# A change to a kernel

A Trainium2 kernel in Tile. Each change is traced through the code before it is run; then its result is given, and at the end why.

## The inputs

From the reference program:

~~~python
D_MODEL = 1024
BATCH = 1
SEQ = 512
DEPTH = 2
N_MIXERS = 2
N_CONV = (DEPTH + 1) // 2
N_ATTN = DEPTH // 2
CONV_WIDTH = 31
N_HEADS = 8
HEAD_DIM = D_MODEL // (2 * N_HEADS)
V_DIM = 2 * HEAD_DIM
Q_BLOCK = 128
NUM_BUCKETS = 32
MAX_EXACT = NUM_BUCKETS // 2
MAX_DISTANCE = 128
D_FF = int(math.ceil(8 * D_MODEL / 3 / 256) * 256)
PLE_DIM = 256
EPS = 1e-6
kernel_name = "hybrid_conformer_diffattn_trunk"
_drawn_inputs = setup_inputs
def setup_inputs(seed: int = 0) -> dict:
    key = jax.random.key(seed)
    ks = iter(jax.random.split(key, 64))
    f32 = jnp.float32
    def nrm(shape, scale):
        return jax.random.normal(next(ks), shape, f32) * scale
    def gain(shape):
        return 1.0 + nrm(shape, 0.05)
    D = D_MODEL
    return {
        "x": nrm((BATCH, SEQ, D), 1.0),
        "p": nrm((DEPTH, BATCH, SEQ, PLE_DIM), 1.0),
        "conv_norm_g": gain((N_CONV, D)),
        "conv_w_pw1": nrm((N_CONV, D, 2 * D), D ** -0.5),
        "conv_b_pw1": nrm((N_CONV, 2 * D), 0.02),
        "conv_dw_w": nrm((N_CONV, CONV_WIDTH, D), CONV_WIDTH ** -0.5),
        "conv_dw_b": nrm((N_CONV, D), 0.02),
        "conv_ln_g": gain((N_CONV, D)),
        "conv_ln_b": nrm((N_CONV, D), 0.02),
        "conv_w_pw2": nrm((N_CONV, D, D), D ** -0.5),
        "conv_b_pw2": nrm((N_CONV, D), 0.02),
        "attn_norm_g": gain((N_ATTN, D)),
        "attn_w_qkv": nrm((N_ATTN, D, 3 * D), D ** -0.5),
        "attn_q_norm_g": gain((N_ATTN, HEAD_DIM)),
        "attn_k_norm_g": gain((N_ATTN, HEAD_DIM)),
        "attn_lambda_q1": nrm((N_ATTN, HEAD_DIM), 0.1),
        "attn_lambda_k1": nrm((N_ATTN, HEAD_DIM), 0.1),
        "attn_lambda_q2": nrm((N_ATTN, HEAD_DIM), 0.1),
        "attn_lambda_k2": nrm((N_ATTN, HEAD_DIM), 0.1),
        "attn_sub_norm_g": gain((N_ATTN, V_DIM)),
        "attn_w_o": nrm((N_ATTN, D, D), D ** -0.5),
        "rel_bias": nrm((NUM_BUCKETS, N_HEADS), 0.5),
        "ffn_norm_g": gain((DEPTH, D)),
        "ffn_w_gate": nrm((DEPTH, D, D_FF), D ** -0.5),
        "ffn_w_up": nrm((DEPTH, D, D_FF), D ** -0.5),
        "ffn_w_down": nrm((DEPTH, D_FF, D), D_FF ** -0.5),
        "ple_norm_g": gain((DEPTH, D)),
        "ple_w_gate": nrm((DEPTH, D, D), D ** -0.5),
        "ple_w_proj": nrm((DEPTH, PLE_DIM, D), PLE_DIM ** -0.5),
    }
def setup_inputs(seed=0):
    import zlib
    import numpy as np
    out = dict(_drawn_inputs(seed))
    spreads = {}
    factors = {'conv_b_pw1': 3.077,
     'conv_ln_b': 3.371,
     'attn_q_norm_g': 3.123,
     'attn_k_norm_g': 3.233,
     'attn_lambda_k1': 2.939,
     'attn_lambda_k2': 4.573,
     'attn_sub_norm_g': 2.749,
     'ple_norm_g': 5.69}
    for name, (base, spread) in spreads.items():
        noise = np.random.default_rng([zlib.crc32(name.encode()), seed]).standard_normal(out[name].shape)
        drawn = base * np.exp(spread * noise) if base else spread * noise
        out[name] = __import__('jax').numpy.asarray(drawn.astype(out[name].dtype))
    for name, factor in factors.items():
        out[name] = (out[name] * factor).astype(out[name].dtype)
    return out
~~~

## The kernel

This version passes the check below.

~~~python
import math
from functools import partial
from contextlib import ExitStack
import numpy as np
import concourse.bass as bass
import concourse.tile as tile
from concourse import mybir
from concourse._compat import with_exitstack
from concourse.masks import make_identity
F32 = mybir.dt.float32
F32R = mybir.dt.float32r
AF = mybir.ActivationFunctionType
ALU = mybir.AluOpType
AX = mybir.AxisListType
PSUM = bass.MemoryType.PSUM
DRAM = bass.MemoryType.DRAM
P = 128
S = 512
D = 1024
NC = D // P
NH = 8
DH = 64
KW = 31
DFF = 2816
FC = DFF // P
PARTS = [(0, 8), (8, 8), (16, 6)]
EPS = 1e-6
LAMBDA_INIT = 0.8 - 0.6 * math.exp(-0.3 * 1)
NEG = -1.0e30
RW = 640
VEC = {}
_at = 0
for _n, _c in (
    ("conv_g", 8), ("b_pw1", 16), ("dw_b", 8), ("ln_g", 8), ("ln_b", 8), ("b_pw2", 8),
    ("attn_g", 8), ("ffn_g0", 8), ("ffn_g1", 8), ("ple_g0", 8), ("ple_g1", 8),
    ("sub_g", 1), ("q_g", 1), ("k_g", 1), ("dw_w", 8 * KW),
):
    VEC[_n] = (_at, _c)
    _at += _c
NV = _at
N_PW1, N_PROJ, N_PW2, N_PLE, N_V, N_QK, N_WO = 16, 2, 8, 8, 8, 16, 8
N_FFN = sum(2 * n + NC for _, n in PARTS)
SHIFT = 2
PE_TAPS = (0, 5, 5, 6, 6, 7, 10, 18)
POOL_TAPS = (12, 11, 11, 11, 11, 11, 10, 5)
@with_exitstack
def trunk(ctx, tc, xT, pT, wts, vec, rel, onehot, lamv, out):
    nc = tc.nc
    V, A, G, T = nc.vector, nc.scalar, nc.gpsimd, nc.tensor
    pool = ctx.enter_context(tc.tile_pool(name="sb", bufs=1))
    psum = ctx.enter_context(tc.tile_pool(name="ps", bufs=1, space=PSUM))
    dram = ctx.enter_context(tc.tile_pool(name="dr", bufs=1, space=DRAM))
    uid = [0]
    def sb(shape, tag, bufs, dt=F32):
        uid[0] += 1
        return pool.tile(shape, dt, tag=tag, name=f"{tag}_{uid[0]}", bufs=bufs)
    def ps(tag, bufs, shape=(P, S)):
        uid[0] += 1
        return psum.tile(list(shape), F32, tag=tag, name=f"{tag}_{uid[0]}", bufs=bufs)
    mm = lambda: ps("mm", 4)
    sc = lambda: ps("sc", 2)
    tp = lambda: ps("tp", 2)
    wk = lambda dt=F32, shape=(P, S): sb(list(shape), "wk", 4, dt)
    big = lambda dt=F32, shape=(P, S): sb(list(shape), "big", 5, dt)
    f = lambda ap: ap.bitcast(F32)
    vt = sb([P, NV], "vec", 1)
    NVA = VEC["dw_w"][0]
    nc.scalar.dma_start(vt[:, :NVA], vec[:, :NVA])
    def col(name, i=0):
        a, _ = VEC[name]
        return vt[:, a + i : a + i + 1]
    ident = sb([P, P], "ident", 1)
    make_identity(nc, ident)
    ones = sb([P, P], "ones", 1)
    V.memset(ones, 1.0)
    mhalf = sb([P, 8], "mhalf", 1)
    V.memset(mhalf, -0.5)
    wnext = [0]
    def weight(n=1024, pieces=1, between=()):
        i = wnext[0]
        wnext[0] += 1
        raw = sb([P, 1024], "wraw", 2)
        hi = sb([P, 1024], "whi", 4, F32R)
        lo = sb([P, 1024], "wlo", 4, F32R)
        for k in range(pieces):
            cut = slice(k * n // pieces, (k + 1) * n // pieces)
            nc.sync.dma_start(raw[:, cut], wts[i, :, cut])
            if k < len(between):
                between[k]()
            A.copy(hi[:, cut], raw[:, cut])
            V.tensor_tensor(lo[:, cut], raw[:, cut], f(hi[:, cut]), ALU.subtract)
        return hi, lo
    def mm3(acc, a, b, first, last):
        (ah, al), (bh, bl) = a, b
        T.matmul(acc, al, bh, start=first, stop=False)
        T.matmul(acc, ah, bl, start=False, stop=False)
        return T.matmul(acc, ah, bh, start=False, stop=last)
    def wpart(w, k):
        return tuple(t[:, k * P : (k + 1) * P] for t in w)
    def both(t):
        return t[0], t[1]
    h = [sb([P, S], f"h{c}", 1) for c in range(NC)]
    def split_scaled(src, scale, hi, lo):
        A.activation(hi, src, AF.Copy, scale=scale)
        V.scalar_tensor_tensor(lo, src, scale, f(hi), ALU.mult, ALU.subtract)
    class Norm:
        def __init__(self, g, acc_engine=None):
            self.g, self.u, self.acc = g, [], sb([P, S], "acc", 1)
            self.eng = acc_engine or G
        def chunk(self, c):
            hi = sb([P, S], f"A{2 * c}", 1, F32R)
            lo = sb([P, S], f"A{2 * c + 1}", 1, F32R)
            split_scaled(h[c], col(self.g, c), hi, lo)
            self.u.append((hi, lo))
            if c == 0:
                A.activation(self.acc, h[c], AF.Square)
            else:
                sq = wk()
                A.activation(sq, h[c], AF.Square)
                self.eng.tensor_tensor(self.acc, self.acc, sq, ALU.add)
        def columns(self):
            t = tp()
            for b in range(4):
                T.matmul(t[:, b : b + 1], self.acc[:, b * P : (b + 1) * P], ones[:, 0:1], start=True, stop=True)
            return rsqrt_cols(t[:, 0:4], 4, 1.0 / D)
        def rows(self):
            r = sb([P, S], "rb", 1)
            A.copy(r, to_rows(self.columns()))
            return r
    def rsqrt_cols(src, n, inv):
        v = sb([P, 8], "v8", 2)
        V.tensor_scalar(v[:, :n], src, inv, EPS, ALU.mult, ALU.add)
        r = sb([P, 8], "r8", 2)
        G.tensor_tensor(r[:, :n], v[:, :n], mhalf[:, :n], ALU.pow)
        return r[:, :n]
    def to_rows(r):
        dg = wk()
        V.tensor_tensor(
            dg.rearrange("p (b t) -> p b t", b=4),
            ident.unsqueeze(1).to_broadcast([P, 4, P]),
            r.unsqueeze(2).to_broadcast([P, 4, P]),
            ALU.mult,
        )
        t = tp()
        T.matmul(t, ones, dg, start=True, stop=True)
        return t
    norm = Norm("conv_g")
    def load(c):
        return lambda: nc.sync.dma_start(h[c], xT[c])
    w0 = weight(pieces=2, between=(load(0),))
    norm.chunk(0)
    w1 = weight(pieces=2, between=(load(1), load(2)))
    pairs = [(w1, w0)]
    for c in range(3, NC):
        load(c)()
    nc.sync.dma_start(vt[:, NVA:], vec[:, NVA:])
    for c in range(1, NC):
        norm.chunk(c)
    NPE = max(PE_TAPS)
    dwh = sb([P, NC, NPE], "dwh", 1, F32R)
    dwl = sb([P, NC, NPE], "dwl", 1, F32R)
    dww = vt[:, VEC["dw_w"][0] : VEC["dw_w"][0] + NC * KW].rearrange("p (c j) -> p c j", c=NC)[:, :, 0:NPE]
    A.copy(dwh, dww)
    V.tensor_tensor(dwl, dww, f(dwh), ALU.subtract)
    def pfeatures(layer):
        raw = sb([P, 1024], "wraw", 2)
        nc.sync.dma_start(raw, pT[layer])
        hi, lo = sb([P, 1024], "C1", 2, F32R), sb([P, 1024], "C2", 2, F32R)
        A.copy(hi, raw)
        V.tensor_tensor(lo, raw, f(hi), ALU.subtract)
        return hi, lo
    def project(ph, m, w, o, step=lambda: None):
        acc = mm()
        for k in range(2):
            mm3(
                acc,
                wpart(w, 2 * (m % 4) + k),
                tuple(t[:, k * S : (k + 1) * S] for t in ph),
                k == 0,
                k == 1,
            )
            step()
        A.copy(o, acc)
        return o
    y = []
    PAD = KW - 1
    ups = {}
    accs = {}
    dgs = [0]
    parts = {}
    last_tap = [None]
    rb = None
    def half(w):
        acc = mm()
        for k in range(NC):
            mm3(acc, wpart(w, k), norm.u[k], k == 0, k == NC - 1)
        return acc
    def wt(c, j):
        return col("dw_w", c * KW + j)
    def pe_taps(c):
        acc = accs[c] = sc()
        if not PE_TAPS[c]:
            return
        uh, ul = parts[c]
        for j in range(PE_TAPS[c]):
            if j % 2 == 0:
                dg = sb([P, 4, P], f"D{dgs[0] % 8}", 1, F32R)
                dgs[0] += 1
            dh, dl = dg[:, j % 2 * 2], dg[:, j % 2 * 2 + 1]
            A.activation(dh, ident, AF.Copy, scale=f(dwh[:, c, j : j + 1]))
            A.activation(dl, ident, AF.Copy, scale=f(dwl[:, c, j : j + 1]))
            last_tap[0] = mm3(
                acc, (dh, dl), (uh[:, j : j + S], ul[:, j : j + S]),
                j == 0, j == PE_TAPS[c] - 1 and c < SHIFT,
            )
        if c >= SHIFT:
            T.matmul(acc, one1, shift[0], start=False, stop=False)
            last_tap[0] = T.matmul(acc, one1, shift[1], start=False, stop=True)
    def other_taps(c):
        up, acc = ups[c], accs[c]
        tap = lambda j: up[:, j : j + S]
        a, b = PE_TAPS[c], PE_TAPS[c] + POOL_TAPS[c]
        pacc = wk()
        for j in range(a, b):
            if j == a:
                A.activation(pacc, tap(j), AF.Identity, scale=wt(c, j), bias=col("dw_b", c))
            else:
                pr = sb([P, S], f"C{2 + j % 2}", 2)
                A.activation(pr, tap(j), AF.Copy, scale=wt(c, j))
                G.tensor_tensor(pacc, pacc, pr, ALU.add)
        if not a:
            V.tensor_scalar(acc, tap(b), wt(c, b), None, ALU.mult)
            b += 1
        for j in range(b, KW):
            V.scalar_tensor_tensor(acc, tap(j), wt(c, j), acc, ALU.mult, ALU.add)
        yc = sb([P, S], f"B{c}", 1)
        V.tensor_tensor(yc, acc, pacc, ALU.add)
        y.append(yc)
    one1 = sb([1, P], "one1", 1, F32R)
    A.copy(one1, ones[0:1, :])
    shift = sb([1, S], "bias", 2, F32R), sb([1, S], "bias", 2, F32R)
    sums = {}
    def moments(c):
        if c == 0:
            t = sums["first"] = tp()
            T.matmul(t, ones, y[0], start=True, stop=True)
            A.activation(shift[0], t[0:1, :], AF.Copy, scale=-1.0 / P)
            V.scalar_tensor_tensor(shift[1], t[0:1, :], -1.0 / P, f(shift[0]), ALU.mult, ALU.subtract)
        if c < SHIFT:
            V.scalar_tensor_tensor(y[c], sums["first"], -1.0 / P, y[c], ALU.mult, ALU.add)
        if c < SHIFT - 1:
            return
        for i in range(SHIFT) if c == SHIFT - 1 else (c,):
            if i == 0:
                sums["sq"] = tp()
            if i == 1:
                sums["mean"] = tp()
            sq = wk()
            A.activation(sq, y[i], AF.Square)
            if i > 0:
                T.matmul(sums["mean"], ones, y[i], start=(i == 1), stop=(i == NC - 1))
            T.matmul(sums["sq"], ones, sq, start=(i == 0), stop=(i == NC - 1))
    for c in range(NC):
        wa, wg = pairs[c]
        if c == 0:
            pg, pa = half(wg), half(wa)
            rb = norm.rows()
        if c + 1 < NC:
            pairs.append((weight(), weight())[::-1])
        if c > 0:
            pg = half(wg)
            pe_taps(c - 1)
            pa = half(wa)
        tg, ta = big(), big()
        V.tensor_tensor(tg, pg, rb, ALU.mult)
        A.activation(tg, tg, AF.Sigmoid, bias=col("b_pw1", 8 + c))
        V.tensor_tensor(ta, pa, rb, ALU.mult)
        up = ups[c] = sb([P, S + PAD], f"C{c % 2}", 2)
        G.memset(up[:, :PAD], 0.0)
        V.scalar_tensor_tensor(up[:, PAD:], ta, col("b_pw1", c), tg, ALU.add, ALU.mult)
        if PE_TAPS[c]:
            parts[c] = sb([P, S + PAD], "wth", 2, F32R), sb([P, S + PAD], "wtl", 2, F32R)
            A.copy(parts[c][0], up)
            V.tensor_tensor(parts[c][1], up, f(parts[c][0]), ALU.subtract)
        if c > 0:
            other_taps(c - 1)
        if c > 1:
            with tc.issue_after(last_tap[0].ins):
                moments(c - 2)
    pe_taps(NC - 1)
    with tc.issue_after(last_tap[0].ins):
        moments(NC - 2)
    other_taps(NC - 1)
    moments(NC - 1)
    vs = sb([P, 8], "v8", 2)
    junk = wk()
    for at, t in ((4, sums["mean"]), (0, sums["sq"])):
        for b in range(4):
            last_sum = V.tensor_tensor_reduce(
                out=junk[:, b * P : (b + 1) * P], in0=t[:, b * P : (b + 1) * P], in1=ident,
                scale=1.0 / D, scalar=0.0, op0=ALU.mult, op1=ALU.add, accum_out=vs[:, at + b : at + b + 1],
            )
    V.tensor_tensor(vs[:, 4:8], vs[:, 4:8], vs[:, 4:8], ALU.mult)
    V.tensor_tensor(vs[:, 0:4], vs[:, 0:4], vs[:, 4:8], ALU.subtract)
    lrow = to_rows(rsqrt_cols(vs[:, 0:4], 4, 1.0))
    with tc.issue_after(last_sum.ins):
        for c in range(NC):
            V.scalar_tensor_tensor(y[c], sums["mean"], -1.0 / D, y[c], ALU.mult, ALU.add)
    pp = []
    ph = pfeatures(0)
    for m in range(NC):
        if m % 4 == 0:
            w = weight()
        with tc.issue_after(last_tap[0].ins):
            pp.append(project(ph, m, w, sb([P, S], f"D{m}", 1)))
    z = []
    for c in range(NC):
        V.tensor_tensor(y[c], y[c], lrow, ALU.mult)
        A.activation(y[c], y[c], AF.Silu, scale=col("ln_g", c), bias=col("ln_b", c))
        hi = sb([P, S], f"A{2 * c}", 1, F32R)
        lo = sb([P, S], f"A{2 * c + 1}", 1, F32R)
        A.copy(hi, y[c])
        V.tensor_tensor(lo, y[c], f(hi), ALU.subtract)
        z.append((hi, lo))
    def linear(n_in, src, consume, group0=1, before=None, after=None):
        m = 0
        while m < NC:
            g = group0 if m == 0 else 1
            ws = [weight(n_in * P) for _ in range(g)]
            accs = [mm() for _ in range(g)]
            for k in range(n_in):
                if before:
                    before(k)
                for w_, a_ in zip(ws, accs):
                    mm3(a_, wpart(w_, k), src[k], k == 0, k == n_in - 1)
                    if after:
                        after()
            for i in range(g):
                consume(m + i, accs[i])
            m += g
    norm = Norm("ffn_g0")
    def add_conv(m, acc):
        V.scalar_tensor_tensor(h[m], acc, col("b_pw2", m), h[m], ALU.add, ALU.add)
        norm.chunk(m)
    linear(NC, z, add_conv, 3)
    def ffn(norm, after):
        rb = None
        for at, (f0, n) in enumerate(PARTS):
            hid = []
            for i in range(n):
                wg, wu = weight(), weight()
                pg, pu = mm(), mm()
                for k in range(NC):
                    mm3(pg, wpart(wg, k), norm.u[k], k == 0, k == NC - 1)
                for k in range(NC):
                    mm3(pu, wpart(wu, k), norm.u[k], k == 0, k == NC - 1)
                if rb is None:
                    rb = norm.rows()
                tg, tu = big(), big()
                V.tensor_tensor(tg, pg, rb, ALU.mult)
                A.activation(tg, tg, AF.Silu)
                V.tensor_tensor(tu, pu, rb, ALU.mult)
                V.tensor_tensor(tu, tu, tg, ALU.mult)
                hl = sb([P, 2, S], f"B{i}", 1, F32R)
                A.copy(hl[:, 0], tu)
                V.tensor_tensor(hl[:, 1], tu, f(hl[:, 0]), ALU.subtract)
                hid.append((hl[:, 0], hl[:, 1]))
            def add(m, acc):
                V.tensor_tensor(h[m], acc, h[m], ALU.add)
                if at == len(PARTS) - 1:
                    after.chunk(m)
            linear(n, hid, add, 2)
    def ple(norm, pp, after):
        rb = []
        def gate(m, acc):
            if not rb:
                rb.append(norm.rows())
            t = big()
            V.tensor_tensor(t, acc, rb[0], ALU.mult)
            A.activation(t, t, AF.Sigmoid)
            V.tensor_tensor(t, t, pp[m], ALU.mult)
            V.tensor_tensor(h[m], h[m], t, ALU.add)
            after(m)
        linear(NC, norm.u, gate)
    n2 = Norm("ple_g0")
    ffn(norm, n2)
    norm = Norm("attn_g")
    ple(n2, pp, norm.chunk)
    rl = sb([33, NH], "rl", 1)
    V.memset(rl, 1.0)
    nc.scalar.dma_start(rl[0:32, :], rel)
    oh = sb([33, RW], "C0", 2)
    nc.scalar.dma_start(oh, onehot)
    brow = sb([NH, RW], "C1", 2)
    for k in range(2):
        t = tp()
        T.matmul(t[0:NH, 0 : RW // 2], rl, oh[:, k * (RW // 2) : (k + 1) * (RW // 2)], start=True, stop=True)
        V.tensor_copy(brow[:, k * (RW // 2) : (k + 1) * (RW // 2)], t[0:NH, 0 : RW // 2])
    scr = dram.tile([NH, RW], F32, tag="scr", name="scr")
    nc.scalar.dma_start(scr, brow)
    def bias(hd):
        b = sb([P, S], "bias", 2)
        nc.scalar.dma_start(b, bass.AP(scr.tensor, scr.offset + hd * RW, [[1, P], [1, S]]))
        return b
    lv = wk(F32, (P, 4, DH))
    nc.scalar.dma_start(lv, bass.AP(lamv.tensor, lamv.offset, [[0, P], [DH, 4], [1, DH]]))
    V.tensor_tensor(lv[:, 0:2], lv[:, 0:2], lv[:, 2:4], ALU.mult)
    lam = sb([P, 4], "lam", 1)
    V.tensor_reduce(out=lam[:, 0:2], in_=lv[:, 0:2], op=ALU.add, axis=AX.X)
    A.activation(lam[:, 0:2], lam[:, 0:2], AF.Exp)
    V.tensor_tensor(lam[:, 2:3], lam[:, 1:2], lam[:, 0:1], ALU.subtract)
    V.tensor_scalar(lam[:, 3:4], lam[:, 2:3], -LAMBDA_INIT, None, ALU.add)
    mlam = lam[:, 3:4]
    gains = sb([P, 2], "gains", 1)
    V.tensor_scalar(gains[:, 0:1], col("q_g"), float(DH) ** -0.5, None, ALU.mult)
    V.tensor_scalar(gains[:, 1:2], col("sub_g"), 1.0 - LAMBDA_INIT, None, ALU.mult)
    u = norm.u
    rcol = [None]
    def slab():
        ws = [weight() for _ in range(4)]
        return [
            tuple(t[:, j * S : (j + 1) * S] for t in ws[k])
            for k in range(4)
            for j in range(2)
        ]
    def tokens(ws, tb, between=()):
        acc = mm()
        for k in range(NC):
            a = tuple(t[:, tb * P : (tb + 1) * P] for t in u[k])
            mm3(acc, a, ws[k], k == 0, k == NC - 1)
            if k < len(between) and between[k]:
                between[k]()
        if rcol[0] is None:
            r = sb([P, 4], "rcol", 1)
            V.tensor_copy(r, norm.columns())
            rcol[0] = r
        return acc, rcol[0][:, tb : tb + 1]
    val = {}
    for s in range(2):
        ws = slab()
        for tb in range(4):
            acc, r = tokens(ws, tb)
            vt_ = sb([P, 4, 2, P], f"B{4 * s + tb}", 1, F32R)
            a3 = acc.rearrange("p (h d) -> p h d", h=4)
            A.activation(vt_[:, :, 0, :], a3, AF.Copy, scale=r)
            V.scalar_tensor_tensor(vt_[:, :, 1, :], a3, r, f(vt_[:, :, 0, :]), ALU.mult, ALU.subtract)
            for i in range(4):
                val[4 * s + i, tb] = vt_[:, i].rearrange("p a d -> p (a d)")
    qk = {}
    def unit(pair, ws, tb, between):
        if tb == 0:
            qk[pair] = [sb([P, 2, S], f"C{i}", 2, F32R) for i in range(4)]
        acc, r = tokens(ws, tb, between)
        q = big()
        A.activation(q, acc, AF.Copy, scale=r)
        sq = wk()
        G.tensor_tensor(sq, q, q, ALU.mult)
        ss = sb([P, 8], "v8", 2)
        V.tensor_reduce(out=ss, in_=sq.rearrange("p (g d) -> p g d", g=8), op=ALU.add, axis=AX.X)
        rs = rsqrt_cols(ss, 8, 1.0 / DH)
        q3 = q.rearrange("p (g d) -> p g d", g=8)
        G.tensor_tensor(q3, q3, rs.unsqueeze(2).to_broadcast([P, 8, DH]), ALU.mult)
        return pair, tb, q
    def unit_end(pair, tb, q):
        qh, ql, kh, kl = qk[pair]
        t = tp()
        for i in range(4):
            T.transpose(t[:, i * P : (i + 1) * P], q[:, i * P : (i + 1) * P], ident)
        t4 = t.rearrange("p (h c t) -> p h c t", h=2, c=2)
        for c, g, hi, lo in ((0, gains[:, 0:1], qh, ql), (1, col("k_g"), kh, kl)):
            cut = slice(tb * P, (tb + 1) * P)
            A.activation(hi[:, :, cut], t4[:, :, c], AF.Copy, scale=g)
            V.scalar_tensor_tensor(lo[:, :, cut], t4[:, :, c], g, f(hi[:, :, cut]), ALU.mult, ALU.subtract)
    biases = {}
    state = {}
    def stage_s(hd, qb):
        if qb == 0:
            biases[hd] = bias(hd)
        b = biases[hd]
        n = (qb + 1) * P
        brev = bass.AP(b.tensor, b.offset + (S - 1) - (S - n), [list(b.ap[0]), [-1, n]])
        qh, ql, kh, kl = qk[hd // 2]
        i = hd % 2
        es, st = [], sb([P, 8], "st", 4)
        for c in range(2):
            rows = slice(c * DH, (c + 1) * DH)
            cut = slice(qb * P, (qb + 1) * P)
            acc = sc()
            mm3(
                acc[:, :n],
                (qh[rows, i, cut], ql[rows, i, cut]),
                (kh[rows, i, 0:n], kl[rows, i, 0:n]),
                True, True,
            )
            e = big()
            V.tensor_tensor_reduce(
                out=e[:, :n], in0=acc[:, :n], in1=brev, scale=-1.0, scalar=3.0e38,
                op0=ALU.add, op1=ALU.min, accum_out=st[:, c : c + 1],
            )
            A.activation(e[:, :n], e[:, :n], AF.Exp, scale=-1.0, bias=st[:, c : c + 1], accum_out=st[:, 2 + c : 3 + c])
            es.append(e)
        V.reciprocal(st[:, 4:6], st[:, 2:4])
        V.tensor_tensor(st[:, 6:7], st[:, 5:6], mlam, ALU.mult)
        V.tensor_scalar(es[1][:, :n], es[1][:, :n], st[:, 6:7], None, ALU.mult)
        V.scalar_tensor_tensor(es[0][:, :n], es[0][:, :n], st[:, 4:5], es[1][:, :n], ALU.mult, ALU.add)
        state[hd, qb] = es[0]
    def stage_t(hd, qb):
        w_ = state[hd, qb]
        n = (qb + 1) * P
        t = tp()
        for k in range(qb + 1):
            T.transpose(t[:, k * P : (k + 1) * P], w_[:, k * P : (k + 1) * P], ident)
        hi, lo = sb([P, S], "wth", 2, F32R), sb([P, S], "wtl", 2, F32R)
        A.copy(hi[:, :n], t[:, :n])
        V.tensor_tensor(lo[:, :n], t[:, :n], f(hi[:, :n]), ALU.subtract)
        state[hd, qb] = hi, lo
    oacc = {}
    osb = {}
    def stage_a(hd, qb):
        if qb % 2 == 0:
            oacc[hd, qb // 2] = mm()
        o = oacc[hd, qb // 2][:, (qb % 2) * 2 * P : (qb % 2 + 1) * 2 * P]
        hi, lo = state[hd, qb]
        for k in range(qb + 1):
            cut = slice(k * P, (k + 1) * P)
            T.matmul(o, hi[:, cut], val[hd, k], start=(k == 0), stop=False)
            T.matmul(o[:, 0:P], lo[:, cut], val[hd, k][:, 0:P], start=False, stop=(k == qb))
        if qb % 2 == 1:
            if qb == 1:
                osb[hd] = sb([P, S], f"D{hd}", 1)
            half = osb[hd][:, (qb // 2) * 2 * P : (qb // 2 + 1) * 2 * P].rearrange("p (a d) -> p a d", a=2)
            t4 = oacc[hd, qb // 2].rearrange("p (a c d) -> p a c d", a=2, c=2)
            A.copy(half, t4[:, :, 1])
            V.tensor_tensor(half, t4[:, :, 0], half, ALU.add)
        if qb == 3:
            o_ = osb[hd]
            sq = wk()
            A.activation(sq, o_, AF.Square)
            ss = sb([P, 8], "v8", 2)
            V.tensor_reduce(out=ss[:, 0:4], in_=sq.rearrange("p (g d) -> p g d", g=4), op=ALU.add, axis=AX.X)
            rs = rsqrt_cols(ss[:, 0:4], 4, 1.0 / P)
            o3 = o_.rearrange("p (g d) -> p g d", g=4)
            G.tensor_tensor(o3, o3, rs.unsqueeze(2).to_broadcast([P, 4, P]), ALU.mult)
    ot = {}
    def stage_o(hd):
        t = tp()
        for i in range(4):
            T.transpose(t[:, i * P : (i + 1) * P], osb[hd][:, i * P : (i + 1) * P], ident)
        hi = sb([P, S], f"A{2 * hd}", 1, F32R)
        lo = sb([P, S], f"A{2 * hd + 1}", 1, F32R)
        split_scaled(t, gains[:, 1:2], hi, lo)
        ot[hd] = (hi, lo)
    todo = [(hd, qb) for hd in range(NH) for qb in range(4)]
    stages = []
    for n in range(len(todo) + 3):
        for stage, at in ((stage_s, n), (stage_t, n - 2), (stage_a, n - 3)):
            if 0 <= at < len(todo):
                stages.append((n, partial(stage, *todo[at])))
    def take(n):
        got, stages[:n] = [s for _, s in stages[:n]], []
        return got
    waiting = None
    for pair in range(4):
        ws = slab()
        for tb in range(4):
            between = take(6) if 4 * pair + tb > 4 else [None] * 6
            if waiting:
                between.append(partial(unit_end, *waiting))
            waiting = unit(pair, ws, tb, between)
    unit_end(*waiting)
    done = [0]
    def step():
        if stages:
            n, s = stages.pop(0)
            s()
        else:
            n = 99
        while done[0] < NH and (n - 6) // 4 > done[0]:
            stage_o(done[0])
            done[0] += 1
    ph = pfeatures(1)
    pp = []
    for m in range(NC):
        if m % 4 == 0:
            w = weight()
        step()
        if m < 4:
            o = sb([P, S], f"D{m}", 1)
        elif m % 2 == 0:
            o2 = sb([P, 2, S], "C0" if m == 4 else "C3", 2)
            o = o2[:, 0]
        else:
            o = o2[:, 1]
        pp.append(project(ph, m, w, o, step))
    def heads_until(k):
        while done[0] <= k:
            step()
    norm = Norm("ffn_g1")
    def add_attn(m, acc):
        V.tensor_tensor(h[m], acc, h[m], ALU.add)
        norm.chunk(m)
    linear(NC, ot, add_attn, 2, heads_until, step)
    n2 = Norm("ple_g1")
    ffn(norm, n2)
    def store(m):
        nc.sync.dma_start(out[m], h[m])
    ple(n2, pp, store)
def _stationary(w):
    k, n = w.shape
    return w.reshape(k // P, P, n // P, P).transpose(2, 1, 0, 3).reshape(n // P, P, k)
def _moving(w):
    return w.reshape(4, 2, P, S).transpose(0, 2, 1, 3).reshape(4, P, 2 * S)
def _onehot():
    i = np.arange(RW)
    n = i - (P - 1)
    m = np.maximum(n, 1).astype(np.float32)
    large = 16 + (np.log(m / np.float32(16)) / np.float32(math.log(8)) * np.float32(16)).astype(np.int32)
    b = np.where(n < 16, np.maximum(n, 0), np.minimum(large, 31))
    oh = np.zeros((33, RW), np.float32)
    keep = n >= 0
    oh[b[keep], i[keep]] = 1.0
    oh[32, ~keep] = NEG
    return oh
def _layout(a):
    def pad(t):
        return np.concatenate([t, np.zeros(t.shape[:2] + (1024 - t.shape[2],), t.dtype)], 2) if t.shape[2] < 1024 else t
    tiles = []
    pw1 = _stationary(a["conv_w_pw1"][0])
    for c in range(NC):
        tiles += [pw1[8 + c], pw1[c]]
    def proj(i):
        t = _stationary(a["ple_w_proj"][i])
        return [t[4 * j : 4 * j + 4].transpose(1, 0, 2).reshape(P, 1024) for j in range(2)]
    def ffn(i):
        g, u = _stationary(a["ffn_w_gate"][i]), _stationary(a["ffn_w_up"][i])
        r = []
        for f0, n in PARTS:
            for c in range(f0, f0 + n):
                r += [g[c], u[c]]
            r += list(pad(_stationary(a["ffn_w_down"][i][f0 * P : (f0 + n) * P])))
        return r
    tiles += proj(0)
    tiles += list(_stationary(a["conv_w_pw2"][0]))
    tiles += ffn(0)
    tiles += list(_stationary(a["ple_w_gate"][0]))
    qkv = a["attn_w_qkv"][0]
    for s in range(2):
        tiles += list(_moving(qkv[:, 2 * D + s * S : 2 * D + (s + 1) * S]))
    for pr in range(4):
        cols = []
        for hd in (2 * pr, 2 * pr + 1):
            cols += [qkv[:, hd * P : (hd + 1) * P], qkv[:, D + hd * P : D + (hd + 1) * P]]
        tiles += list(_moving(np.concatenate(cols, 1)))
    tiles += proj(1)
    tiles += list(_stationary(a["attn_w_o"][0]))
    tiles += ffn(1)
    tiles += list(_stationary(a["ple_w_gate"][1]))
    def chunks(v):
        return v.reshape(-1, P).T
    vecs = {
        "conv_g": a["conv_norm_g"][0], "b_pw1": a["conv_b_pw1"][0], "dw_b": a["conv_dw_b"][0],
        "ln_g": a["conv_ln_g"][0], "ln_b": a["conv_ln_b"][0], "b_pw2": a["conv_b_pw2"][0],
        "attn_g": a["attn_norm_g"][0], "ffn_g0": a["ffn_norm_g"][0], "ffn_g1": a["ffn_norm_g"][1],
        "ple_g0": a["ple_norm_g"][0], "ple_g1": a["ple_norm_g"][1], "sub_g": a["attn_sub_norm_g"][0],
        "q_g": np.tile(a["attn_q_norm_g"][0], 2), "k_g": np.tile(a["attn_k_norm_g"][0], 2),
    }
    cols = [chunks(vecs[n]) for n in VEC if n != "dw_w"]
    cols.append(a["conv_dw_w"][0].T.reshape(NC, P, KW).transpose(1, 0, 2).reshape(P, NC * KW))
    return {
        "xT": a["x"][0].T.reshape(NC, P, S),
        "pT": a["p"][:, 0].transpose(0, 2, 1).reshape(2, 2, P, S).transpose(0, 2, 1, 3).reshape(2, P, 2 * S),
        "wts": np.stack(tiles),
        "vec": np.concatenate(cols, 1),
        "rel": a["rel_bias"],
        "onehot": _onehot(),
        "lamv": np.stack([a[f"attn_lambda_{n}"][0] for n in ("q1", "q2", "k1", "k2")]),
    }
def kernel(**inputs):
    import concourse.bacc as bacc
    from concourse.bass_utils import run_bass_kernel_spmd
    arrays = {k: np.ascontiguousarray(v) for k, v in _layout({k: np.asarray(v) for k, v in inputs.items()}).items()}
    nc = bacc.Bacc("TRN2", target_bir_lowering=False, num_devices=1)
    ins = {
        k: nc.dram_tensor(f"in_{k}", v.shape, mybir.dt.from_np(v.dtype), kind="ExternalInput").ap()
        for k, v in arrays.items()
    }
    out = nc.dram_tensor("out_t", (NC, P, S), F32, kind="ExternalOutput").ap()
    with tile.TileContext(nc, schedule_with_timeline_sim=True) as tc:
        trunk(tc, *ins.values(), out)
    r = run_bass_kernel_spmd(nc, [{f"in_{k}": v for k, v in arrays.items()}], core_ids=[0])
    got = np.asarray(r.results[0]["out_t"])
    return np.ascontiguousarray(got.reshape(D, S).T)[None]
~~~

## The check

Each version is built for the chip and then run in the instruction-level simulator with its race detector on. The run must end, and the outputs must be finite and agree with the reference within bounds. A version can fail by a data race, a semaphore race, a deadlock, NaN or inf, wrong values, a read of memory that it has not written, or a refusal by the build. The simulator fills memory that was never written with NaN and refuses most reads of bytes that still belong to an earlier tile. Tile gives a tile its slot at its first write; tiles of one tag take their slots in the order in which the code first writes them, while other ready work may be reordered; a deadlock over slots is found when the kernel is built. The race detector takes semaphore waits and drains, with what follows from them, as order. Queue order serves between TensorE's matmuls and transposes, except in the row-tile case below; on another engine it does not order a compute instruction's write after an earlier compute instruction's read, whatever the distance. It also counts as data races, when nothing orders them, two engines on one PSUM bank and 32-partition quadrant, reads included; two matmuls from different row tiles of one tiling mode into one bank and quadrant; and two Pool instructions in which different Q7 cores both read or both write the same 16 partitions, the cores being counted from each operand's start partition. A wait on an engine's compute instruction covers its earlier compute instructions. Most reads of SBUF or PSUM bytes last written under another tensor's name are refused, padding included.

## Change 1, to the kernel above

~~~diff
--- before.py
+++ after.py
@@ -127,9 +127,10 @@
             r = sb([P, S], "rb", 1)
             A.copy(r, to_rows(self.columns()))
             return r
+    last_v = [None]
     def rsqrt_cols(src, n, inv):
         v = sb([P, 8], "v8", 2)
-        V.tensor_scalar(v[:, :n], src, inv, EPS, ALU.mult, ALU.add)
+        last_v[0] = V.tensor_scalar(v[:, :n], src, inv, EPS, ALU.mult, ALU.add)
         r = sb([P, 8], "r8", 2)
         G.tensor_tensor(r[:, :n], v[:, :n], mhalf[:, :n], ALU.pow)
         return r[:, :n]
@@ -284,11 +285,12 @@
             V.tensor_tensor(parts[c][1], up, f(parts[c][0]), ALU.subtract)
         if c > 0:
             other_taps(c - 1)
-        if c > 1:
+        if c > 2:
             with tc.issue_after(last_tap[0].ins):
-                moments(c - 2)
+                moments(c - 3)
     pe_taps(NC - 1)
     with tc.issue_after(last_tap[0].ins):
+        moments(NC - 3)
         moments(NC - 2)
     other_taps(NC - 1)
     moments(NC - 1)
@@ -296,14 +298,14 @@
     junk = wk()
     for at, t in ((4, sums["mean"]), (0, sums["sq"])):
         for b in range(4):
-            last_sum = V.tensor_tensor_reduce(
+            V.tensor_tensor_reduce(
                 out=junk[:, b * P : (b + 1) * P], in0=t[:, b * P : (b + 1) * P], in1=ident,
                 scale=1.0 / D, scalar=0.0, op0=ALU.mult, op1=ALU.add, accum_out=vs[:, at + b : at + b + 1],
             )
     V.tensor_tensor(vs[:, 4:8], vs[:, 4:8], vs[:, 4:8], ALU.mult)
     V.tensor_tensor(vs[:, 0:4], vs[:, 0:4], vs[:, 4:8], ALU.subtract)
     lrow = to_rows(rsqrt_cols(vs[:, 0:4], 4, 1.0))
-    with tc.issue_after(last_sum.ins):
+    with tc.issue_after(last_v[0].ins):
         for c in range(NC):
             V.scalar_tensor_tensor(y[c], sums["mean"], -1.0 / D, y[c], ALU.mult, ALU.add)
     pp = []
@@ -314,14 +316,15 @@
         with tc.issue_after(last_tap[0].ins):
             pp.append(project(ph, m, w, sb([P, S], f"D{m}", 1)))
     z = []
-    for c in range(NC):
-        V.tensor_tensor(y[c], y[c], lrow, ALU.mult)
-        A.activation(y[c], y[c], AF.Silu, scale=col("ln_g", c), bias=col("ln_b", c))
-        hi = sb([P, S], f"A{2 * c}", 1, F32R)
-        lo = sb([P, S], f"A{2 * c + 1}", 1, F32R)
-        A.copy(hi, y[c])
-        V.tensor_tensor(lo, y[c], f(hi), ALU.subtract)
-        z.append((hi, lo))
+    with tc.manual_schedule(engines={V.engine, A.engine}):
+        for c in range(NC + 2):
+            if c < NC:
+                V.tensor_tensor(y[c], y[c], lrow, ALU.mult)
+                A.activation(y[c], y[c], AF.Silu, scale=col("ln_g", c), bias=col("ln_b", c))
+                z.append((sb([P, S], f"A{2 * c}", 1, F32R), sb([P, S], f"A{2 * c + 1}", 1, F32R)))
+                A.copy(z[c][0], y[c])
+            if c >= 2:
+                V.tensor_tensor(z[c - 2][1], y[c - 2], f(z[c - 2][0]), ALU.subtract)
     def linear(n_in, src, consume, group0=1, before=None, after=None):
         m = 0
         while m < NC:
@@ -342,7 +345,8 @@
     def add_conv(m, acc):
         V.scalar_tensor_tensor(h[m], acc, col("b_pw2", m), h[m], ALU.add, ALU.add)
         norm.chunk(m)
-    linear(NC, z, add_conv, 3)
+    with tc.issue_after(last_v[0].ins):
+        linear(NC, z, add_conv, 3)
     def ffn(norm, after):
         rb = None
         for at, (f0, n) in enumerate(PARTS):
~~~

### Trace

1. Hunks in order.
 - `rsqrt_cols`: the Vector `tensor_scalar` into `v8` is recorded in `last_v[0]`. Same operands.
 - Main loop: `if c > 1: moments(c - 2)` becomes `if c > 2: moments(c - 3)`. After the loop `moments(NC - 3)` is added before `moments(NC - 2)`. Touches PSUM tag `tp` (`first`, `sq`, `mean`), `y` in tags `B0..B7`, tag `wk`, and the two `shift` tiles of tag `bias`.
 - Statistics: `last_sum` is dropped, and the `y` mean subtraction now queues behind `last_v[0]`.
 - Normalise loop: runs NC + 2 trips inside `tc.manual_schedule` for Vector and Scalar. The `lo` subtract moves two chunks later. Tags `A0..A15`.
 - `linear(NC, z, add_conv, 3)` is wrapped in `issue_after(last_v[0].ins)`.

2. `rsqrt_cols`. `last_v[0] = V.tensor_scalar(v[:, :n], src, inv, EPS, ALU.mult, ALU.add)` computes the same thing. `rows()` during chunk 0 sets it first, and the call inside `lrow = to_rows(rsqrt_cols(vs[:, 0:4], 4, 1.0))` sets it again. The value is therefore never None at either `issue_after`; that `lrow` line closes the question.

3. Main loop: are all chunks covered exactly once? At c = 3 comes `moments(0)`, at c = 4 `moments(1)`, at c = 7 `moments(4)`. After the loop come `moments(5)`, `moments(6)`, then after `other_taps(7)`, `moments(7)`. That is 0 to 7 once each. The `start`/`stop` flags at i = 0, i = 1 and i = 7 stay with their chunks, so the count closes.

4. Does each `moments(c)` have its `y[c]`? `y.append(yc)` happens in `other_taps(c - 1)` at trip c. At c = 3 the list holds y[0], y[1], y[2], and `moments(0)` reads y[0]. `moments(5)` after the loop reads y[5], appended at c = 6. `moments(6)` reads y[6], appended at c = 7. This direction only gained slack.

5. The opposite direction: what does `moments` write that others read? `moments(0)` holds the only writes of the shift tiles:
 `A.activation(shift[0], t[0:1, :], AF.Copy, scale=-1.0 / P)` and `V.scalar_tensor_tensor(shift[1], ...)`.
 The line `shift = sb([1, S], "bias", 2, F32R), sb(...)` only names the tiles and writes no bytes. The readers are in `pe_taps`:
 `if c >= SHIFT: T.matmul(acc, one1, shift[0], start=False, stop=False)` and the same with `shift[1]`, `stop=True`. SHIFT is 2, so the first reader is `pe_taps(2)`.

6. Running the trips in the old code:
 - c = 1: `pe_taps(0)` returns early because PE_TAPS[0] is 0; `other_taps(0)` follows.
 - c = 2: `pe_taps(1)` has 1 < SHIFT, so no shift read; `other_taps(1)`; then `moments(0)` writes shift.
 - c = 3: `pe_taps(2)` reads shift. Write came first.

7. The same trips in the new code:
 - c = 2: `pe_taps(1)`, `other_taps(1)`, and `if c > 2` is false, so there is no `moments`.
 - c = 3: `pg = half(wg)`, then `pe_taps(2)`. PE_TAPS[2] is 5, so there is no early return. Five taps of `mm3` are issued with `stop` false because `c < SHIFT` is false, then the two matmuls read `shift[0]` and `shift[1]`. Only afterwards, following `other_taps(2)`, does `moments(0)` write them.
 The reads of chunk 2 are therefore emitted ahead of the only writes of those tiles.

8. Could the scheduler place `moments(0)` earlier and rescue the read? Dependencies follow the order of the code: the matmul comes first, so the later activation is a write after a read and must wait for it. The block also carries `issue_after(last_tap[0].ins)`, and `last_tap[0]` at that point is exactly the second shift matmul of chunk 2. The `ones` by y[0] matmul that feeds shift is on TensorE, so it is queued behind that reader. No legal order puts the write first.

9. Could the bytes have been filled under another name? Tag `bias` has two slots, and its other users are `b = sb([P, S], "bias", 2)` in `bias(hd)`, which run in the attention phase much later. At c = 3 no tile of the tag has had a first write, so the shift tiles have no slot given by a write and nothing valid to read. `one1`, the other operand, is written by `A.copy(one1, ones[0:1, :])`, so only shift is at fault.

10. If the read were let through to memory, it would be the simulator's NaN fill accumulated into the `sc` bank of chunk 2. The refused unwritten read comes earlier than any NaN seen in an output. A cycle over slots is less likely: the reader waits on no writer, because none precedes it.

11. PSUM `tp`, two slots: `first`, then `sq`, then `mean`. At `moments(1)` both y[0] and y[1] are shifted by `first` before `tp()` is called for `sq` and `mean`. `mean` takes the slot of `first` once its two Vector readers are done. Between c = 3 and c = 4 no other `tp` tile is allotted, since `norm.rows()` ran at c = 0. No trouble from the delay here.

12. Mean subtraction behind `last_v[0]`: the `tensor_scalar` depends on `vs`, which depends on the reduces of `mean` and `sq`. The subtractions read `mean` and y, and nothing on the path to `last_v[0]` reads the subtracted y. `to_rows` then takes a `tp` slot, that of `sq`, freed by its reduces. No cycle.

13. Normalise loop, c = 0 to 9. At c = 0, 1 only the front half runs. At c = 2, `z[0][1]` is written from y[0] and `z[0][0]`; at c = 8, 9, chunks 6 and 7. `z[c]` is appended before `A.copy(z[c][0], ...)`, so the indices hold. Each `A` tag has one buffer; the previous holders are `norm.u`, last read by `half(wa)` at c = 7, before this loop. How `manual_schedule` works inside is not printed, but within the block each engine's operands come from lines above.

14. `linear` behind `last_v[0]`: the edge is only for Vector instructions, which come after that instruction in the code anyway. No backward edge arises.

15. Weighing. The certain fault, on every schedule, is that `pe_taps(2)` at c = 3 reads `shift[0]` and `shift[1]` before `moments(0)`, their only writer, in the same trip. NaN on the way or a build refusal are only other guises of it. The forecast is a read of memory never written.

Verdict before the run: it reads memory that it has not written, or goes out of bounds (chance of passing: 3 in 100).

### Result

The version read memory that it had not written, or went out of bounds.

~~~text
RuntimeError: Attempt to read data for sbuf tensor bias_46_170 (id: 51) accessed memory that's uninitialized
~~~

## Trying a fix

Step 7 found it: the message's `bias_46_170`, a tile of tag `bias`, is one of the `shift` pair read by `pe_taps(2)`. With `moments(0)` one trip later, `SHIFT` must become 3, so that chunk 2 leaves the shift to `moments(2)`.

~~~diff
--- before.py
+++ after.py
@@ -41,5 +41,5 @@
 N_PW1, N_PROJ, N_PW2, N_PLE, N_V, N_QK, N_WO = 16, 2, 8, 8, 8, 16, 8
 N_FFN = sum(2 * n + NC for _, n in PARTS)
-SHIFT = 2
+SHIFT = 3
 PE_TAPS = (0, 5, 5, 6, 6, 7, 10, 18)
 POOL_TAPS = (12, 11, 11, 11, 11, 11, 10, 5)
~~~

`pe_taps(2)` now ends its group at its fifth tap; `pe_taps(3)`, at trip 4, is the first reader, after `moments(0)` at trip 3. `moments(2)` subtracts `first` from `y[2]`, then opens `sq` and `mean` and sums chunks 0 to 2. The two `tp` slots still suffice, since `first` has its last reader before `mean` is written. The remaining risk is a fault hidden in `manual_schedule` or in the order of the Vector queue; it looks small. Chance of passing: 87 in 100.

The patched version passed the check.

The run confirms that `SHIFT = 3` cures the fault under the check; the patched version was not run on a chip. No order is added and no line of the change is undone. The price: chunk 2's shift leaves TensorE for a Vector subtraction, and `sq` and `mean` open only in `moments(2)`. "`SHIFT` must become 3" is too strong: writing `shift` ahead of `pe_taps(2)` would also do. "sums chunks 0 to 2" holds for `sq`; `mean` starts at chunk 1.

## Why change 1 failed

The rule is a fact of the check: most reads of unwritten memory are refused, those of these two matmuls included, and naming a tile writes nothing. Before the change `moments(0)` came at trip 2, after `other_taps(1)`, which put both writes ahead of `pe_taps(2)` at trip 3. By the code a chip would be harmed too (not run): whatever SBUF held would be added to every partition of chunk 2's accumulator, and chunk 2 feeds the layer norm.

The trace in hindsight. Steps 5 to 8 decided it, and they hold. Step 11 is false in a detail: it says that `mean` gets the slot of `first` "once its two Vector readers are done". In the failing version `first` has three Vector reads (for `shift[1]`, `y[0]` and `y[1]`) and one Scalar read (for `shift[0]`); the patched version adds a fourth Vector read, for `y[2]`. The slot conclusion survives. Step 13 left open how `manual_schedule` works inside; the patched version keeps that block, the late `moments` calls and the `last_v` edges, and its pass settles those doubts for the check only.

To carry over. When a call in a software-pipelined loop is delayed by a trip, list every tile it writes, beyond the data it consumes, and compare the place of each write with that of the first reader that needs it: the trip first and, where the trips are the same as here, the order of the calls within the trip.
